# A change to a kernel

A Trainium2 kernel in raw Bass. Each change is traced through the code before it is run; then its result is given, and at the end why.

## The inputs

From the reference program:

~~~python
D_MODEL = 1024
BATCH = 1
SEQ = 256
DEPTH = 2
GRID_W = 64
CTX_LEN = 256
N_EVEN = (DEPTH + 1) // 2
N_ODD = DEPTH // 2
EPS = 1e-6
N_MOD = 6
GROUP_DIM = 64
HY_WIDTH = 3 * D_MODEL // 4
FN_WIDTH = D_MODEL - HY_WIDTH
FN_GROUPS = FN_WIDTH // GROUP_DIM
EVEN_IN = 3 * HY_WIDTH + FN_WIDTH
HY_EMB_DIM = 33
HY_FILTER_HIDDEN = 64
HY_DECAY_TARGET = 1e-2
HY_FAST_DECAY_PCT = 0.3
HY_SLOW_DECAY_PCT = 1.5
D_FF = ((8 * D_MODEL // 3 + 255) // 256) * 256
HEAD_DIM = 64
N_Q_HEADS = (D_MODEL // 2) // HEAD_DIM
N_KV_HEADS = 2
Q_PER_KV = N_Q_HEADS // N_KV_HEADS
ATT_WIDTH = N_Q_HEADS * HEAD_DIM
KV_WIDTH = N_KV_HEADS * HEAD_DIM
SC_WIDTH = D_MODEL - ATT_WIDTH
ODD_IN = ATT_WIDTH + 2 * KV_WIDTH + 3 * SC_WIDTH
WINDOW = 128
BLOCK = 128
ROPE_BASE = 10000.0
N_EXPERTS = 8
TOP_K = 2
D_FF_EXPERT = 7 * D_MODEL // 2
NEG_INF = -1e30
kernel_name = "hybrid_hyena_fnet_shortconv_swa_moe_dit"
~~~

The reference program's inputs, by name, type and shape:

~~~text
x: float32 [1, 256, 1024]
c: float32 [1, 1024]
ctx: float32 [1, 256, 1024]
c_ctx: float32 [1024]
e_ada_w: float32 [1, 1024, 6144]
e_ada_b: float32 [1, 6144]
e_norm1: float32 [1, 1024]
e_norm2: float32 [1, 1024]
e_w_in: float32 [1, 1024, 2560]
e_hy_short: float32 [1, 3, 2304]
e_hy_w1: float32 [1, 33, 64]
e_hy_b1: float32 [1, 64]
e_hy_freq: float32 [1, 64]
e_hy_w2: float32 [1, 64, 64]
e_hy_b2: float32 [1, 64]
e_hy_w3: float32 [1, 64, 1536]
e_hy_skip: float32 [1, 768]
e_w_out: float32 [1, 1024, 1024]
e_ffn_wg: float32 [1, 1024, 2816]
e_ffn_wu: float32 [1, 1024, 2816]
e_ffn_wd: float32 [1, 2816, 1024]
o_ada_w: float32 [1, 1024, 6144]
o_ada_b: float32 [1, 6144]
o_norm1: float32 [1, 1024]
o_norm2: float32 [1, 1024]
o_w_in: float32 [1, 1024, 2304]
o_q_norm: float32 [1, 64]
o_k_norm: float32 [1, 64]
o_sink: float32 [1, 8]
o_sc_conv: float32 [1, 3, 512]
o_w_out: float32 [1, 1024, 1024]
o_router_w: float32 [1, 1024, 8]
o_router_b: float32 [1, 8]
o_moe_wg: float32 [1, 8, 1024, 3584]
o_moe_wu: float32 [1, 8, 1024, 3584]
o_moe_wd: float32 [1, 8, 3584, 1024]
~~~

## The kernel

This version passes the check below. Parts that the changes do not touch are left out, as marked.

~~~python
from contextlib import ExitStack
import numpy as np
import concourse.bass as bass
from concourse import mybir
F32 = mybir.dt.float32
F32R = mybir.dt.float32r
I32 = mybir.dt.int32
ACT = mybir.ActivationFunctionType
ALU = mybir.AluOpType
AX = mybir.AxisListType
P = 128
D = 1024
KT = D // P
L = 256
T = 2 * L
EPS = 1e-6
HY = 768
HT = HY // P
HALF = HY // 2
FF_PAIRS = 2816 // 256
NEXP = 8
CHUNK = 512
NCH = 3584 // CHUNK
ROUND_BLOCKS = 6 * NCH
OVER = 3
NTAB = NEXP + OVER + 1
RAW = 6
# ... lines 28 to 40 stand in the diff
OWIN_TILES = [4, 5, 0, 1, 2, 3] + [6 + s + i for i in range(4) for s in (4, 8, 0)]
VEC = {}
def _columns():
    at = 0
# ... lines 45 to 47 left out
        VEC[name] = slice(at, at + n)
        at += n
    return at
NVEC = _columns()
# ... lines 52 to 58 left out
class Steps:
    def __init__(self, engine, sem):
        self.engine, self.sem, self.n = engine, sem, 0
    def step(self, instruction):
# ... lines 63 to 72 stand in the diff
        def sb(name, shape, dt=F32, where=ctx):
            return where.enter_context(nc.sbuf_tensor(name, shape, dt))
        def sem(name):
            return ctx.enter_context(nc.semaphore(name))
        raw = sb("raw", [P, RAW, BLK])
        whi = sb("whi", [P, SPLIT, BLK], F32R)
        wlo = sb("wlo", [P, SPLIT, BLK], F32R)
        hhi = sb("hhi", [P, KT, T], F32R)
        hlo = sb("hlo", [P, KT, T], F32R)
        vec = sb("vec", [P, NVEC])
        ident = sb("ident", [P, P])
        mean = sb("mean", [P, P])
# ... lines 85 to 91 stand in the diff
        even = ExitStack()
        kf = sb("kf", [P, 5, HY], where=even)
        dft = sb("dft", [P, 2, 512], where=even)
        start = ExitStack()
        xin = sb("xin", [P, KT, T], where=start)
        dft2 = sb("dft2", [P, 2, 256], where=start)
        decay = sb("decay", [P, 2, HY], where=start)
# ... lines 99 to 102 left out
        w3 = sb("w3", [64, 2 * HY], where=start)
        w12 = sb("w12", [64, 128], where=start)
        zt = sb("zt", [33, L], where=start)
        sarg = sb("sarg", [64, L], where=start)
        sred = sb("sred", [64, L], where=start)
        sq0 = sb("sq0", [P, 2, T], where=start)
        ssum0 = sb("ssum0", [P, T], where=start)
        rstd0 = sb("rstd0", [P, T], where=start)
# ... lines 111 to 119 left out
        res = sb("res", [P, KT, T])
        norm = ExitStack()
        sq = sb("sq", [P, 2, T], where=norm)
        ssum = sb("ssum", [P, T], where=norm)
        rstd = sb("rstd", [P, T], where=norm)
        ffn = ExitStack()
        facc = sb("facc", [P, KT, T], where=ffn)
        ahi = sb("ahi", [P, 2, T], F32R, where=ffn)
        alo = sb("alo", [P, 2, T], F32R, where=ffn)
# ... lines 129 to 199 left out
        ps = [ctx.enter_context(nc.psum_tensor(f"ps{i}", [P, 512], F32)) for i in range(8)]
        raw_loaded = [sem(f"raw_loaded{i}") for i in range(RAW)]
# ... lines 202 to 207 stand in the diff
        c_four = sem("c_four")
        c_g = sem("c_g")
# ... lines 210 to 212 left out
        c_moe = sem("c_moe")
        c_iota = sem("c_iota")
# ... lines 215 to 221 stand in the diff
        f_taps = sem("f_taps")
        f_abs = sem("f_abs")
# ... lines 224 to 230 stand in the diff
        n_root = sem("n_root")
        n_h = sem("n_h")
        n_hi = sem("n_hi")
        n_ready = sem("n_ready")
        w_ps = sem("w_ps")
# ... lines 236 to 247 left out
        x_prod = sem("x_prod")
        x_spec = sem("x_spec")
# ... lines 250 to 255 stand in the diff
        ff_lo = sem("ff_lo")
        ff_d = sem("ff_d")
        ff_added = sem("ff_added")
# ... lines 259 to 305 left out
        block = ctx.enter_context(nc.Block())
# ... lines 307 to 310 left out
        def col(name, i=0, n=1):
            at = VEC[name].start + i
            return vec[:, at:at + n]
# ... lines 314 to 318 left out
        def _(sp):
            def load(slot, uses, src, n=BLK):
                if not (isinstance(uses, int) and uses == 1):
                    sp.wait_ge(raw_free[slot], uses - 1)
# ... lines 323 to 340 stand in the diff
                load(*block_at(J_OWOUT + j), a["w_oout"][j])
# ... lines 342 to 346 left out
            sp.wait_ge(r_tab, 1)
# ... lines 348 to 355 left out
        def _(pe):
            mm = nc.tensor.matmul
            def wait_block(j, turn=0, per=0):
                slot, uses = block_at(j, turn, per)
                pe.wait_ge(raw_free[slot], uses)
            def three(dst, w, x, start, stop):
                mm(dst, w[0], x[0], start=start, stop=False)
                mm(dst, w[0], x[1], start=False, stop=False)
                return mm(dst, w[1], x[0], start=False, stop=stop)
            def hidden(k, n):
# ... lines 366 to 381 stand in the diff
                    pe.wait_ge(f_taps, 1)
                for t in range(2):
                    for side in range(2):
                        m = mm(ps[2 * side + t][:, 0:HALF], sred[:, t * P:(t + 1) * P],
                               w3[:, side * HY + h * HALF:side * HY + (h + 1) * HALF], start=True, stop=True)
                m.then_inc(f_ps, 1)
            def filter_spectrum(h):
                pe.wait_ge(f_taps, h + 1)
                tiles = ((dft, 0, hs), (dft2, P, hs), (dft, P, hs), (dft2, 0, hd), (dft, 3 * P, hd))
                for m_, (table, at, src) in enumerate(tiles):
                    n = 5 * h + m_
                    if n >= 2:
                        pe.wait_ge(f_kcopy, n - 1)
                    for k in range(2):
                        m = mm(ps[4 + n % 2][:, 0:HALF], table[:, k, at:at + P], src[:, k, :],
                               start=(k == 0), stop=(k == 1))
                    m.then_inc(f_k, 1)
# ... lines 399 to 428 stand in the diff
                    pe.wait_ge(ut_copy, c - 1)
                for s in range(4):
                    m = nc.tensor.transpose(ps[4 + c % 2][:, s * P:(s + 1) * P], u[:, c, s * P:(s + 1) * P], ident[:])
                m.then_inc(ut_ps, 1)
# ... lines 433 to 448 stand in the diff
            transpose_u(4)
            transpose_u(5)
            pe.wait_ge(c_four, 32)
            pe.wait_ge(w_free, 2 * WIN)
# ... lines 453 to 497 left out
            def project_out(j0, order, width, ready):
                for n in range(KT):
# ... lines 500 to 502 left out
                    if n >= 4:
                        pe.wait_ge(res_done, ready[0] + n - 3)
                    for i, k in enumerate(order):
                        if n == 0:
                            pe.wait_ge(m_ready, ready[1][i])
                        m = three(ps[n % 4][:, 0:width], weights(j0 + j, k * 256 + q * P), hidden(k, width),
                                  i == 0, i == KT - 1)
# ... lines 510 to 547 stand in the diff
                if y == 0:
# ... lines 549 to 553 left out
                mm(ps[4 + y % 2][:], bd64[:], qsq[:, y], start=True, stop=True).then_inc(q_ms, 1)
# ... lines 555 to 564 left out
            for n in range(2 * OWIN):
# ... lines 566 to 570 left out
                width = T if n < 2 else L
# ... lines 572 to 746 left out
        def _(act):
            def copy(dst, src, scale=1.0):
                return nc.scalar.activation(dst, src, ACT.Copy, scale=scale)
            def split(j, turn=0, per=0, n=BLK):
                slot, uses = block_at(j, turn, per)
                act.wait_ge(raw_loaded[slot], uses * 16)
                if per or j >= SPLIT:
                    act.wait_ge(used, turn * per + (j - SPLIT + 1) if per else j - SPLIT + 1)
                copy(whi[:, j % SPLIT, 0:n], raw[:, slot, 0:n]).then_inc(hi_made, 1)
            done = [0]
# ... lines 757 to 777 stand in the diff
                for m in range(5):
# ... lines 779 to 809 stand in the diff
                         ps[4 + c % 2][:].rearrange("p (s c) -> p s c", s=4)).then_inc(ut_copy, 1)
# ... lines 811 to 815 left out
            act.wait_ge(u_made, HT)
# ... lines 817 to 829 left out
            for j in range(WOUT):
                act.wait_ge(used, J_WOUT + j + 1)
                until(J_WOUT + j + 4)
            norm_act(1, res, lambda d: (res_done, d + 1), sq, rstd, T, J_FFN)
            def silu(turn):
                for q in range(2):
                    act.wait_ge(ff_lo, turn)
                    nc.scalar.activation(sil[:, q], ps[q][:], ACT.Silu).then_inc(ff_silu, 1)
            def split_a(turn):
# ... lines 839 to 860 stand in the diff
                nc.scalar.activation(rr[:], ps[4 + y % 2][:], ACT.Sqrt, bias=eps[:]).then_inc(q_root, 1)
            for n in range(2 * OWIN):
                until(min(J_OWIN + n // 2 + 3, J_MOE))
                if n < 6 or (n - 6) % 3 == 0:
                    act.wait_ge(*((used, J_OWIN + n // 2 + 1) if n % 2 else (q_ps, n // 2 + 1)))
                src = ps[n % 4]
                if n == 0:
                    nc.scalar.activation(qsq[:, 0], src[:], ACT.Square).then_inc(q_sq, 1)
# ... lines 869 to 871 left out
                elif n < 6:
                    y, at = n // 2, (n % 2) * L
# ... lines 874 to 962 left out
        def _(dve):
            vv = nc.vector
            own = Steps(dve, dve_s)
            def split(j, turn=0, per=0, n=BLK):
                slot, uses = block_at(j, turn, per)
                if slot == POOL_SLOT:
                    return
                dve.wait_ge(hi_made, turn * per + (j + 1) if per else j + 1)
                vv.tensor_tensor(wlo[:, j % SPLIT, 0:n], raw[:, slot, 0:n], whi[:, j % SPLIT, 0:n].bitcast(F32),
                                 ALU.subtract).then_inc(raw_free[slot], 1)
            done = [0]
# ... lines 974 to 983 stand in the diff
                own.step(vv.tensor_scalar(sarg[:], ps[i][0:64, 0:L], col("b1" if i == 0 else "b2")[0:64],
                                          col("freq")[0:64], ALU.add, ALU.mult))
                own.step(vv.tensor_scalar(rstd0[0:64, 0:L], sarg[:], float(1 / (2 * np.pi)), ROUND, ALU.mult, ALU.add))
                own.step(vv.tensor_scalar(rstd0[0:64, 0:L], rstd0[0:64, 0:L], ROUND, None, ALU.subtract))
                for part in TURN:
# ... lines 989 to 996 stand in the diff
                for t in range(2):
                    vv.tensor_tensor(hf[:, t], ps[t][:, 0:HALF], decay[:, t, h * HALF:(h + 1) * HALF], ALU.mult)
                    m = vv.tensor_tensor(hb[:, t], ps[2 + t][:, 0:HALF], decay[:, t, h * HALF:(h + 1) * HALF], ALU.mult)
                own.step(m)
# ... lines 1001 to 1020 stand in the diff
                def lo(d):
                    dve.wait_ge(n_hi, 8 * n + d + 1)
                    h = sqb[:, d % 2, 0:width] if full is None else full[:, d, :]
                    vv.tensor_tensor(hlo[:, d, 0:width], h, hhi[:, d, 0:width].bitcast(F32),
                                     ALU.subtract).then_inc(n_ready, 1)
                for d in range(KT):
                    h = sqb[:, d % 2, 0:width] if full is None else full[:, d, :]
                    if d >= 2:
                        dve.wait_ge(n_ready, 8 * n + d - 1)
                    own.step(vv.tensor_tensor(h, src[:, d, 0:width], rs[:, 0:width], ALU.mult))
                    for s in range(width // L):
                        m = vv.tensor_scalar(h[:, s * L:(s + 1) * L], h[:, s * L:(s + 1) * L], gain[:, n, d, s:s + 1],
                                             mod[:, shift + d, s:s + 1], ALU.mult, ALU.add)
                    m.then_inc(n_h, 1)
# ... lines 1035 to 1049 stand in the diff
                src = half(ps[n % 4][:])
                dve.wait_ge(w_mid, n - 1)
                own.step(vv.scalar_tensor_tensor(out=dst[:, :, 1:L], in0=src[:, :, 0:L - 1], scalar=col("short", tile),
                                                 in1=dst[:, :, 1:L], op0=ALU.mult, op1=ALU.add))
                vv.scalar_tensor_tensor(out=dst[:, :, 0:L - 1], in0=src[:, :, 1:L], scalar=col("short", 36 + tile),
                                        in1=dst[:, :, 0:L - 1], op0=ALU.mult, op1=ALU.add).then_inc(w_free, 1)
# ... lines 1056 to 1061 stand in the diff
                                 ALU.subtract).then_inc(m_ready, 1)
            def products(i):
                dve.wait_ge(x_ps, i + 1)
                dve.wait_ge(m_ps, i + 2)
                at = slice(i * P, (i + 1) * P)
# ... lines 1067 to 1103 left out
            def add_down(turn, last):
                for d in range(KT):
                    if d < KT - 1:
                        dve.wait_ge(ff_d, turn * 7 + d + 1)
# ... lines 1108 to 1114 stand in the diff
                    dve.wait_ge(ff_silu, turn * 2 + (q + 1))
                    vv.tensor_tensor(sil[:, q], sil[:, q], ps[2 + q][:], ALU.mult).then_inc(ff_a, 1)
# ... lines 1117 to 1133 stand in the diff
                    m = vv.scalar_tensor_tensor(out=res[:, d, s * L:(s + 1) * L], in0=facc[:, d, s * L:(s + 1) * L],
                                                scalar=emod[:, 40 + d, s:s + 1], in1=res[:, d, s * L:(s + 1) * L],
                                                op0=ALU.mult, op1=ALU.add)
                m.then_inc(res_done, 1)
# ... lines 1138 to 1145 left out
            def qk_turn(y):
# ... lines 1147 to 1159 left out
                else:
                    for g in range(2):
                        rows = slice(64 * g, 64 * g + 64)
# ... lines 1163 to 1171 left out
            for n in range(2 * OWIN):
                until(min(J_OWIN + n // 2 + 3, J_MOE))
                i, kind = (n - 6) // 3, (n - 6) % 3
# ... lines 1175 to 1348 left out
        def _(pool):
            gp = nc.gpsimd
            def split(j, turn=0, per=0, n=BLK):
                slot, uses = block_at(j, turn, per)
                if slot != POOL_SLOT:
                    return
                pool.wait_ge(hi_made, turn * per + (j + 1) if per else j + 1)
                gp.tensor_tensor(wlo[:, j % SPLIT, 0:n], raw[:, slot, 0:n], whi[:, j % SPLIT, 0:n].bitcast(F32),
                                 ALU.subtract).then_inc(raw_free[slot], 1)
            done = [0]
# ... lines 1359 to 1365 stand in the diff
                    pool.wait_ge(n_sq, 8 * n + d + 1)
                    if d > 1:
                        pool.wait_ge(n_sum, 7 * n + d - 1)
                    first = sqb[:, 0, 0:width] if d == 1 else s[:, 0:width]
# ... lines 1370 to 1381 stand in the diff
                pool.wait_ge(x_prod, i + 1)
                gp.tensor_tensor(tmp[:, 0], tmp[:, 0], tmp[:, 1], ALU.subtract)
                gp.tensor_tensor(tmp[:, 2], tmp[:, 2], tmp[:, 3], ALU.add).then_inc(x_spec, 1)
            until(J_WOUT + 3)
            pool.wait_ge(m_ready, 8)
            pool.dma_start(res[:], a["xt"].rearrange("(k p) t -> p k t", p=P)).then_inc(c_res, 16)
            until(J_FFN)
            sums(1, sq, ssum, T)
# ... lines 1390 to 1400 stand in the diff
            gp.memset(kpad[:], 0.0).then_inc(zeroed, 1)
            gp.memset(vpad[:], 0.0).then_inc(zeroed, 1)
            for src, dst in ((a["c_rope"], rope[:]), (a["c_sq"][2], rot[:]), (a["c_sq"][3], bd64[:])):
                pool.dma_start(dst, src).then_inc(c_odd, 16)
# ... lines 1405 to 1426 left out
def tables():
# ... lines 1428 to 1437 left out
    rows = lambda x: np.ascontiguousarray(
# ... lines 1439 to 1454 left out
    decay = np.exp(-pos[:, None] * deltas[None])
# ... lines 1456 to 1458 left out
    turn = place * freq[:, None]
# ... lines 1460 to 1480 left out
def column_tiles(w):
    n = w.shape[1] // 256
    return w.reshape(KT, P, n, 256).transpose(2, 1, 0, 3).reshape(n, P, BLK)
def by_tiles(w, order, axis):
    tiles = np.split(w, w.shape[axis] // P, axis)
    return np.concatenate([tiles[i] for i in order], axis)
def vectors(x):
# ... lines 1488 to 1490 left out
    def cols(a):
# ... lines 1492 to 1506 left out
def layout(x):
    a = {k: np.ascontiguousarray(v, dtype=np.float32) for k, v in tables().items()}
    a["c_vec"] = vectors(x)
    a["xt"] = np.concatenate([x["x"][0].T, x["ctx"][0].T], 1)
    a["c_w12"] = np.zeros((64, P), np.float32)
# ... lines 1512 to 1527 stand in the diff
    a["w_oin"] = column_tiles(by_tiles(w, OWIN_TILES, 1))
# ... lines 1529 to 1531 left out
    gate, up = (x[n][0].reshape(NEXP, 2, 4, P, NCH, CHUNK).transpose(4, 0, 1, 3, 2, 5)
                for n in ("o_moe_wg", "o_moe_wu"))
    down = x["o_moe_wd"][0].reshape(NEXP, NCH, 2, 2, P, D).transpose(1, 0, 2, 4, 3, 5)
# ... lines 1535 to 1554 left out
~~~

## The check

Each version is built for the chip and then run in the instruction-level simulator with its race detector on. The run must end, and the outputs must be finite and agree with the reference within bounds. A version can fail by a data race, a semaphore race, a deadlock, NaN or inf, wrong values, a read of memory that it has not written, or a refusal by the build. The simulator fills memory that was never written with NaN and refuses most reads of bytes that still belong to an earlier tile.

## Change 1, to the kernel above

~~~diff
--- before.py
+++ after.py
@@ -28,13 +28,17 @@
 SPLIT = 3
 BLK = 2048
 POOL_SLOT = 5
-ADA_BLOCKS = 48
-WIN, WOUT, FFN = 10, 4, 6 * FF_PAIRS
+ADA, WIN, WOUT = 24, 10, 4
+EARLY = 4
 OWIN, OWOUT = 9, 4
-J_WIN = 0
-J_WOUT = J_WIN + WIN
+FFN_BODY = ["gate", "mod0", "down", "mod1", "up", "mod2"]
+FFN_KINDS = ["gate", "mod0", "mod1", "up", "mod2"] + (FF_PAIRS - 1) * FFN_BODY + ["down", "mod0", "mod1", "mod2"]
+MOD_TILES = {"mod0": range(0, 3), "mod1": range(3, 6), "mod2": range(6, 8)}
+J_WOUT = ADA + WIN
 J_FFN = J_WOUT + WOUT
-J_OWIN = J_FFN + FFN
+J_BODY = J_FFN + 5
+J_TAIL = J_BODY + 6 * (FF_PAIRS - 1)
+J_OWIN = J_FFN + len(FFN_KINDS)
 J_OWOUT = J_OWIN + OWIN
 J_MOE = J_OWOUT + OWOUT
 WIN_TILES = [18, 19] + [s + 2 * i + a for i in range(3) for s in (6, 12, 0) for a in range(2)]
@@ -63,10 +67,16 @@
         instruction.then_inc(self.sem, 1)
         self.n += 1
         self.engine.wait_ge(self.sem, self.n)
+def win_at(b):
+    return 2 * EARLY + 3 * b if b < 8 else 2 * EARLY + 24 + (b - 8)
+def ada_at(c):
+    return 2 * c if c < EARLY else win_at(c - EARLY) + 1
+def width_of(j):
+    kind = FFN_KINDS[j - J_FFN] if J_FFN <= j < J_OWIN else ""
+    return len(MOD_TILES[kind]) * CHUNK if kind in MOD_TILES else BLK
 def block_at(j, turn=0, per=0):
-    b = ADA_BLOCKS + j
-    uses = b // RAW + 1
-    return b % RAW, (uses + turn * (per // RAW) if per else uses)
+    uses = j // RAW + 1
+    return j % RAW, (uses + turn * (per // RAW) if per else uses)
 def build(nc, a, out):
     ctx = ExitStack()
     with ctx:
@@ -85,7 +95,10 @@
         emod = sb("emod", [P, 48, 2])
         omod = sb("omod", [P, 48, 2])
         gain = sb("gain", [P, 4, KT, 2])
-        scond = sb("scond", [P, 16])
+        scond = sb("scond", [P, KT, 2])
+        sc4 = sb("sc4", [P, KT, 4], F32R)
+        rows = sb("rows", [4, 2, CHUNK])
+        pick = sb("pick", [4, 2])
         eps = sb("eps", [P, 1])
         ones = sb("ones", [P, 1])
         il1 = sb("il1", [P, HT])
@@ -202,6 +215,7 @@
         raw_free = [sem(f"raw_free{i}") for i in range(RAW)]
         hi_made = sem("hi_made")
         used = sem("used")
+        c_vec = sem("c_vec")
         c_even = sem("c_even")
         c_x = sem("c_x")
         c_filt = sem("c_filt")
@@ -215,7 +229,6 @@
         setup = sem("setup")
         zeroed = sem("zeroed")
         silu_c = sem("silu_c")
-        mods = sem("mods")
         f_ps = sem("f_ps")
         f_arg = sem("f_arg")
         f_sin = sem("f_sin")
@@ -224,7 +237,6 @@
         f_k = sem("f_k")
         f_kcopy = sem("f_kcopy")
         f_l1 = sem("f_l1")
-        f_il1 = sem("f_il1")
         n_sq = sem("n_sq")
         n_sum = sem("n_sum")
         n_mean = sem("n_mean")
@@ -250,6 +262,11 @@
         skips = sem("skips")
         o_ps = sem("o_ps")
         res_done = sem("res_done")
+        act_s = sem("act_s")
+        rows_made = sem("rows_made")
+        cols_made = sem("cols_made")
+        emod_made = sem("emod_made")
+        oa_read = sem("oa_read")
         ff_silu = sem("ff_silu")
         ff_a = sem("ff_a")
         ff_hi = sem("ff_hi")
@@ -323,18 +340,25 @@
                 sp.dma_start(raw[:, slot, 0:n], src).then_inc(raw_loaded[slot], 16)
             def at(src, i):
                 return src[bass.ds(i, 1)].rearrange("a p n -> p (a n)")
-            for s in range(RAW):
-                load(s, 1, a["w_ada"][s])
-            with sp.Fori(1, ADA_BLOCKS // RAW) as r:
-                for s in range(RAW):
-                    load(s, r + 1, at(a["w_ada"], r * RAW + s))
-            for j in range(WIN):
-                load(*block_at(J_WIN + j), a["w_in"][j])
+            for j in range(2 * EARLY):
+                load(*block_at(j), a["w_ada"][j])
+            for b in range(WIN):
+                load(*block_at(win_at(b)), a["w_in"][b])
+                if EARLY + b < ADA // 2:
+                    for h in range(2):
+                        load(*block_at(ada_at(EARLY + b) + h), a["w_ada"][2 * (EARLY + b) + h])
             for j in range(WOUT):
                 load(*block_at(J_WOUT + j), a["w_out"][j])
-            with sp.Fori(0, FF_PAIRS) as r:
-                for s in range(6):
-                    load(*block_at(J_FFN + s, r, 6), at(a["w_ffn"], r * 6 + s), BLK // 2)
+            def load_ffn(j, src, turn=0, per=0):
+                n = width_of(j)
+                load(*block_at(j, turn, per), src[:, 0:n], n)
+            for j in range(J_FFN, J_BODY):
+                load_ffn(j, a["w_ffn"][j - J_FFN])
+            with sp.Fori(0, FF_PAIRS - 1) as r:
+                for x in range(6):
+                    load_ffn(J_BODY + x, at(a["w_ffn"], r * 6 + (J_BODY - J_FFN + x)), r, 6)
+            for j in range(J_TAIL, J_OWIN):
+                load_ffn(j, a["w_ffn"][j - J_FFN])
             for j in range(OWIN):
                 load(*block_at(J_OWIN + j), a["w_oin"][j])
             for j in range(OWOUT):
@@ -366,16 +390,30 @@
                 return hhi[:, k, 0:n], hlo[:, k, 0:n]
             def weights(j, at):
                 return whi[:, j % SPLIT, at:at + P], wlo[:, j % SPLIT, at:at + P]
-            def modulation(r0, r1, bank=7, first=0):
-                with pe.Fori(r0, r1) as r:
-                    for s in range(RAW):
-                        pe.wait_ge(raw_loaded[s], (r + 1) * 16)
-                        for q in range(2):
-                            dst = ps[bank][:, bass.ds(r * 24 + ((s * 2 + q) * 2 - first * 24), 2)]
-                            for k in range(KT):
-                                m = mm(dst, raw[:, s, k * 256 + q * P:k * 256 + q * P + P],
-                                       scond[:, 2 * k:2 * k + 2], start=(k == 0), stop=(k == KT - 1))
-                        m.then_inc(raw_free[s], 1)
+            def modulation(j, tiles, bank, turn=0, per=0):
+                wait_block(j, turn, per)
+                for i, k in enumerate(tiles):
+                    at = slice(i * CHUNK, (i + 1) * CHUNK)
+                    mm(ps[bank][0:4, :], sc4[:, k, :], whi[:, j % SPLIT, at], start=(k == 0), stop=False)
+                    m = mm(ps[bank][0:4, :], sc4[:, k, :], wlo[:, j % SPLIT, at], start=False, stop=(k == KT - 1))
+                m.then_inc(used, 1)
+            def even_modulation(c):
+                if c:
+                    pe.wait_ge(rows_made, c)
+                for h in range(2):
+                    modulation(ada_at(c) + h, range(4 * h, 4 * h + 4), 6)
+            def to_columns(bank, at, buf, made):
+                pe.wait_ge(rows_made, made)
+                for q in range(4):
+                    m = mm(ps[bank][:, at + 2 * q:at + 2 * q + 2], rows[:, buf, q * P:(q + 1) * P], pick[:],
+                           start=True, stop=True)
+                m.then_inc(cols_made, 1)
+            def even_columns(c):
+                if c == 0:
+                    pe.wait_ge(setup, 3)
+                if c == EARLY:
+                    pe.wait_ge(emod_made, 1)
+                to_columns(7, 8 * c, c % 2, c + 1)
             def filter_taps(h):
                 pe.wait_ge(f_sin, 2)
                 if h:
@@ -399,30 +437,34 @@
                 pe.wait_ge(f_abs, h + 1)
                 for c in range(3):
                     for i, src in enumerate((hf, hf, hb, hb)):
-                        m = mm(ps[6][:, 3 * h + c:3 * h + c + 1], src[:, i % 2, c * P:(c + 1) * P], ones[:],
+                        at = 4 * ADA + 3 * h + c
+                        m = mm(ps[7][:, at:at + 1], src[:, i % 2, c * P:(c + 1) * P], ones[:],
                                start=(i == 0), stop=(i == 3))
                 m.then_inc(f_l1, 1)
-            pe.wait_ge(c_filt, 16 * 6)
+            pe.wait_ge(c_filt, 16 * 2)
             mm(ps[0][0:64, 0:L], w12[0:33, 0:64], zt[:], start=True, stop=True).then_inc(f_ps, 1)
             pe.wait_ge(silu_c, 1)
-            modulation(0, 1)
+            even_modulation(0)
             pe.wait_ge(f_sin, 1)
             mm(ps[1][0:64, 0:L], w12[0:64, 64:128], sred[:], start=True, stop=True).then_inc(f_ps, 1)
-            modulation(1, 2)
+            even_modulation(1)
+            even_columns(0)
+            pe.wait_ge(c_filt, 16 * 6)
             filter_taps(0)
-            modulation(2, 3)
-            pe.wait_ge(setup, 1)
+            even_modulation(2)
+            even_columns(1)
             filter_spectrum(0)
             filter_taps(1)
-            modulation(3, 4)
+            even_modulation(3)
+            even_columns(2)
             filter_spectrum(1)
             def norm_mean(n, s, width):
                 pe.wait_ge(n_sum, 7 * n + 7)
                 if n == 0:
-                    pe.wait_ge(f_il1, 1)
-                mm(ps[6][:, 0:width], mean[:], s[:, 0:width], start=True, stop=True).then_inc(n_mean, 1)
+                    pe.wait_ge(f_kcopy, 10)
+                mm(ps[6 if n else 5][:, 0:width], mean[:], s[:, 0:width], start=True, stop=True).then_inc(n_mean, 1)
             norm_mean(0, ssum0, T)
-            modulation(4, 8, 3, 4)
+            even_columns(3)
             def transpose_u(c):
                 pe.wait_ge(u_made, c + 1)
                 if c >= 2:
@@ -433,16 +475,18 @@
             for n in range(2 * WIN):
                 j, q = n // 2, n % 2
                 if q == 0:
-                    wait_block(J_WIN + j)
+                    wait_block(win_at(j))
                 if n >= 4:
                     pe.wait_ge(w_free, n - 3)
-                if n == 3:
-                    pe.wait_ge(mods, 1)
                 for k in range(KT):
                     if n == 0:
                         pe.wait_ge(n_ready, k + 1)
-                    m = three(ps[n % 4][:], weights(J_WIN + j, k * 256 + q * P), hidden(k, T), k == 0, k == KT - 1)
+                    m = three(ps[n % 4][:], weights(win_at(j), k * 256 + q * P), hidden(k, T), k == 0, k == KT - 1)
                 m.then_inc(used if q else w_ps, 1)
+                if q and EARLY + j < ADA // 2:
+                    even_modulation(EARLY + j)
+                if q and 1 <= j <= ADA // 2 - EARLY:
+                    even_columns(EARLY + j - 1)
                 if n >= 9 and (n - 9) % 6 == 0:
                     transpose_u((n - 9) // 3)
                     transpose_u((n - 9) // 3 + 1)
@@ -510,38 +554,52 @@
                     m.then_inc(used if q else o_ps, 1)
             project_out(J_WOUT, (6, 7, 0, 1, 2, 3, 4, 5), T, (0, range(1, 9)))
             norm_mean(1, ssum, T)
-            def ffn_in(first, bank, free, turn, pair, per):
-                for h in range(2):
-                    j = first + h
-                    wait_block(j, turn, per)
-                    if h == 0 and free is not None:
-                        pe.wait_ge(free, 2 * pair)
-                    for q in range(2):
-                        for kk in range(4):
-                            k = 4 * h + kk
-                            if free is None and bank == 0 and q == 0:
-                                pe.wait_ge(n_ready, 8 + k + 1)
-                            m = three(ps[bank + q][:], weights(j, kk * 256 + q * P), hidden(k, T),
-                                      k == 0, k == KT - 1)
-                    m.then_inc(used, 1)
-            def ffn_down(first, turn, pair, per):
-                wait_block(first, turn, per)
-                wait_block(first + 1, turn, per)
+            def ffn_in(j, bank, free, turn, pair, per):
+                wait_block(j, turn, per)
+                if free is not None:
+                    pe.wait_ge(free, 2 * pair)
+                for q in range(2):
+                    for k in range(KT):
+                        if free is None and bank == 0 and q == 0:
+                            pe.wait_ge(n_ready, 8 + k + 1)
+                        m = three(ps[bank + q][:], weights(j, k * 256 + q * P), hidden(k, T), k == 0, k == KT - 1)
+                m.then_inc(used, 1)
+            def ffn_down(j, turn, pair, per):
+                wait_block(j, turn, per)
                 pe.wait_ge(ff_lo, 2 * pair + 2)
                 for d in range(KT):
-                    pe.wait_ge(ff_added, 8 * pair + d + 1)
-                    m0 = three(ps[4 + d % 4][:], weights(first, d * P), (ahi[:, 0], alo[:, 0]), True, False)
-                    m = three(ps[4 + d % 4][:], weights(first + 1, d * P), (ahi[:, 1], alo[:, 1]), False, True)
-                    if d == KT - 1:
-                        m0.then_inc(used, 1)
+                    if d == 2:
+                        pe.wait_ge(oa_read, pair + 1)
+                    pe.wait_ge(ff_added, 8 * pair + (d + 2 if d >= 3 else 4))
+                    three(ps[4 + d % 3][:], weights(j, d * P), (ahi[:, 0], alo[:, 0]), True, False)
+                    m = three(ps[4 + d % 3][:], weights(j, D + d * P), (ahi[:, 1], alo[:, 1]), False, True)
                     m.then_inc(used if d == KT - 1 else ff_d, 1)
+            def odd_columns(pair):
+                pe.wait_ge(ff_added, 8 * pair + 4)
+                to_columns(6, 0, 0, pair + (ADA // 2 + 1))
+            def odd_modulation(j, kind, turn=0, per=0):
+                modulation(j, MOD_TILES[kind], 7, turn, per)
             ffn_in(J_FFN, 0, None, 0, 0, 0)
-            ffn_in(J_FFN + 2, 2, None, 0, 0, 0)
+            pe.wait_ge(emod_made, 2)
+            odd_modulation(J_FFN + 1, "mod0")
+            odd_modulation(J_FFN + 2, "mod1")
+            ffn_in(J_FFN + 3, 2, None, 0, 0, 0)
+            odd_modulation(J_FFN + 4, "mod2")
             with pe.Fori(0, FF_PAIRS - 1) as r:
-                ffn_in(J_FFN + 4, 0, ff_silu, r, r + 1, 6)
-                ffn_down(J_FFN + 6, r, r, 6)
-                ffn_in(J_FFN + 8, 2, ff_a, r, r + 1, 6)
-            ffn_down(J_FFN + FFN - 2, 0, FF_PAIRS - 1, 0)
+                ffn_in(J_BODY, 0, ff_silu, r, r + 1, 6)
+                odd_columns(r)
+                odd_modulation(J_BODY + 1, "mod0", r, 6)
+                ffn_down(J_BODY + 2, r, r, 6)
+                odd_modulation(J_BODY + 3, "mod1", r, 6)
+                ffn_in(J_BODY + 4, 2, ff_a, r, r + 1, 6)
+                odd_modulation(J_BODY + 5, "mod2", r, 6)
+            odd_columns(FF_PAIRS - 1)
+            ffn_down(J_TAIL, 0, FF_PAIRS - 1, 0)
+            odd_modulation(J_TAIL + 1, "mod0")
+            odd_modulation(J_TAIL + 2, "mod1")
+            odd_modulation(J_TAIL + 3, "mod2")
+            odd_columns(FF_PAIRS)
+            pe.wait_ge(oa_read, FF_PAIRS + 1)
             norm_mean(2, ssum, T)
             def qk_square(y):
                 pe.wait_ge(q_sq, 1 if y == 0 else 1 + 2 * y)
@@ -757,21 +815,34 @@
             def until(j_end):
                 while done[0] < j_end:
                     j = done[0]
-                    split(j, n=BLK // 2 if J_FFN <= j < J_OWIN else BLK)
+                    split(j, n=width_of(j))
                     done[0] += 1
-            for src, dst in ((a["c_vec"], vec[:]), (a["c_sq"][0], ident[:]), (a["c_sq"][1], mean[:])):
+            act.dma_start(vec[:], a["c_vec"]).then_inc(c_vec, 16)
+            for src, dst in ((a["c_z"], zt[:]), (a["c_w12"], w12[:])):
+                act.dma_start(dst, src).then_inc(c_filt, 16)
+            for src, dst in ((a["c_sq"][0], ident[:]), (a["c_sq"][1], mean[:])):
                 act.dma_start(dst, src).then_inc(c_even, 16)
-            for src, dst in ((a["c_z"], zt[:]), (a["c_w12"], w12[:]), (a["c_w3"], w3[:])):
-                act.dma_start(dst, src).then_inc(c_filt, 16)
-            for src, dst in ((a["c_decay"], decay[:]), (a["c_dft"], dft[:]), (a["c_dft2"], dft2[:])):
+            for src, dst in ((a["c_w3"], w3[:]), (a["c_decay"], decay[:])):
                 act.dma_start(dst, src).then_inc(c_filt, 16)
             act.dma_start(xin[:], a["xt"].rearrange("(k p) t -> p k t", p=P)).then_inc(c_x, 16)
-            act.wait_ge(c_even, 48)
-            nc.scalar.activation(scond[:], col("cond", 0, 16), ACT.Silu).then_inc(silu_c, 1)
-            for i in range(2):
+            for src, dst in ((a["c_dft"], dft[:]), (a["c_dft2"], dft2[:])):
+                act.dma_start(dst, src).then_inc(c_filt, 16)
+            act.wait_ge(c_vec, 16)
+            nc.scalar.activation(scond[:], col("cond", 0, 16).rearrange("p (k c) -> p k c", c=2),
+                                 ACT.Silu).then_inc(act_s, 1)
+            act.wait_ge(act_s, 1)
+            copy(sc4[:, :, 0:2], scond[:]).then_inc(act_s, 1)
+            def copy_rows(bank, buf, block, cols):
+                act.wait_ge(used, block)
+                if cols is not None:
+                    act.wait_ge(cols_made, cols)
+                copy(rows[:, buf], ps[bank][0:4, :]).then_inc(rows_made, 1)
+            def even_rows(c):
+                copy_rows(6, c % 2, ada_at(c) + 2, c - 1 if c >= 2 else None)
+            def filter_sine(i):
                 act.wait_ge(f_arg, i + 1)
                 nc.scalar.activation(sred[:], sarg[:], ACT.Sin).then_inc(f_sin, 1)
-            for h in range(2):
+            def filter_out(h):
                 act.wait_ge(f_taps, h + 1)
                 nc.scalar.activation(hf[:], hf[:], ACT.Abs)
                 nc.scalar.activation(hb[:], hb[:], ACT.Abs).then_inc(f_abs, 1)
@@ -779,31 +850,57 @@
                     act.wait_ge(f_k, 5 * h + m + 1)
                     copy(kf[:, m, h * HALF:(h + 1) * HALF], ps[4 + (5 * h + m) % 2][:, 0:HALF]).then_inc(f_kcopy, 1)
             def norm_act(n, src, ready, sqb, rs, width, h_free, full=None):
+                norm_squares(n, src, ready, sqb, width)
+                norm_scale(n, sqb, rs, width, h_free, full)
+            def norm_squares(n, src, ready, sqb, width):
                 for d in range(KT):
                     act.wait_ge(*ready(d))
                     if d >= 2:
                         act.wait_ge(n_sum, 7 * n + max(1, d - 2))
                     nc.scalar.activation(sqb[:, d % 2, 0:width], src[:, d, 0:width], ACT.Square).then_inc(n_sq, 1)
+            def norm_scale(n, sqb, rs, width, h_free, full=None):
                 act.wait_ge(n_mean, n + 1)
-                nc.scalar.activation(rs[:, 0:width], ps[6][:, 0:width], ACT.Sqrt, bias=eps[:]).then_inc(n_root, 1)
+                nc.scalar.activation(rs[:, 0:width], ps[6 if n else 5][:, 0:width], ACT.Sqrt,
+                                     bias=eps[:]).then_inc(n_root, 1)
                 act.wait_ge(used, h_free) if h_free else None
                 for d in range(KT):
                     act.wait_ge(n_h, 8 * n + d + 1)
                     h = sqb[:, d % 2, 0:width] if full is None else full[:, d, :]
                     copy(hhi[:, d, 0:width], h).then_inc(n_hi, 1)
+            until(1)
+            filter_sine(0)
+            until(3)
+            even_rows(0)
+            until(4)
+            filter_sine(1)
+            until(5)
+            even_rows(1)
+            until(7)
+            norm_squares(0, xin, lambda d: (c_x, 16), sq0, T)
+            even_rows(2)
+            filter_out(0)
+            until(8)
+            even_rows(3)
+            filter_out(1)
             act.wait_ge(setup, 2)
-            norm_act(0, xin, lambda d: (c_x, 16), sq0, rstd0, T, 0)
+            norm_scale(0, sq0, rstd0, T, 0)
             for n, tile in enumerate(WIN_TILES):
-                until(J_WIN + n // 2 + 3)
-                act.wait_ge(*((used, n // 2 + 1) if n % 2 else (w_ps, n // 2 + 1)))
+                until(win_at(n // 2) + 3)
+                act.wait_ge(*((used, win_at(n // 2) + 1) if n % 2 else (w_ps, n // 2 + 1)))
                 if n < 2:
                     copy(fnt[:, n], ps[n % 4][:]).then_inc(w_free, 1)
+                    if n:
+                        until(win_at(0) + 5)
+                        even_rows(EARLY)
                     continue
                 i, kind, q = (n - 2) // 6, (n - 2) % 6 // 2, n % 2
                 dst = (tmp[:, q], tmp[:, 2 + q], x0c[:, 2 * i + q])[kind]
                 if kind < 2 and i:
                     act.wait_ge(u_made, 2 * i)
                 nc.scalar.activation(dst, ps[n % 4][:], ACT.Identity, scale=col("short", 18 + tile)).then_inc(w_mid, 1)
+                if n % 2 and EARLY + n // 2 < ADA // 2:
+                    until(win_at(n // 2) + 5)
+                    even_rows(EARLY + n // 2)
                 def copy_u(c):
                     act.wait_ge(ut_ps, c + 1)
                     copy(utok[:, :, c * P:(c + 1) * P],
@@ -839,22 +936,30 @@
                 for q in range(2):
                     act.wait_ge(ff_a, turn + q + 1)
                     copy(ahi[:, q], sil[:, q]).then_inc(ff_hi, 1)
-            until(J_FFN + 4)
-            act.wait_ge(used, J_FFN + 2)
+            def odd_rows(pair, block):
+                copy_rows(7, 0, block, pair + ADA // 2)
+            until(J_FFN + 3)
+            act.wait_ge(used, J_FFN + 1)
             silu(0)
             until(J_FFN + 6)
+            act.wait_ge(used, J_FFN + 4)
             split_a(0)
+            until(J_FFN + 7)
             with act.Fori(0, FF_PAIRS - 1) as r:
-                for x in range(2, 5):
-                    split(J_FFN + 4 + x, r, 6, BLK // 2)
-                act.wait_ge(used, r * 6 + (J_FFN + 6))
+                odd_rows(r, r * 6 + J_BODY)
+                for x in range(2, 4):
+                    split(J_BODY + x, r, 6, width_of(J_BODY + x))
+                act.wait_ge(used, r * 6 + (J_BODY + 1))
                 silu(r * 2 + 2)
-                for x in range(5, 8):
-                    split(J_FFN + 4 + x, r, 6, BLK // 2)
+                for x in range(4, 8):
+                    split(J_BODY + x, r, 6, width_of(J_BODY + x))
                 split_a(r * 2 + 2)
-            done[0] = J_FFN + FFN
+            odd_rows(FF_PAIRS - 1, J_TAIL)
+            done[0] = J_TAIL + 2
+            until(J_OWIN)
+            odd_rows(FF_PAIRS, J_OWIN)
             until(J_OWIN + 1)
-            norm_act(2, res, lambda d: (res_done, 8 + d + 1), sq, rstd, T, J_FFN + FFN - 2)
+            norm_act(2, res, lambda d: (res_done, 8 + d + 1), sq, rstd, T, J_TAIL + 1)
             def qk_root(y):
                 act.wait_ge(q_ms, y + 1)
                 act.wait_ge(q_n, y) if y else None
@@ -974,10 +1079,9 @@
             def until(j_end):
                 while done[0] < j_end:
                     j = done[0]
-                    split(j, n=BLK // 2 if J_FFN <= j < J_OWIN else BLK)
+                    split(j, n=width_of(j))
                     done[0] += 1
-            dve.wait_ge(c_even, 48)
-            for i in range(2):
+            def filter_argument(i):
                 dve.wait_ge(f_ps, i + 1)
                 if i:
                     dve.wait_ge(f_sin, 1)
@@ -989,8 +1093,7 @@
                     own.step(vv.scalar_tensor_tensor(out=sarg[:], in0=rstd0[0:64, 0:L], scalar=-part, in1=sarg[:],
                                                      op0=ALU.mult, op1=ALU.add))
                 vv.tensor_scalar(sarg[:], sarg[:], 3.1415925, -3.1415925, ALU.min, ALU.max).then_inc(f_arg, 1)
-            dve.wait_ge(c_filt, 16 * 6)
-            for h in range(2):
+            def filter_taps(h):
                 dve.wait_ge(f_ps, 3 + h)
                 if h:
                     dve.wait_ge(f_l1, 1)
@@ -1001,20 +1104,28 @@
                 own.step(vv.memset(hb[0:1, 0, :], 0.0))
                 vv.tensor_tensor(hs[:], hf[:], hb[:], ALU.add)
                 vv.tensor_tensor(hd[:], hf[:], hb[:], ALU.subtract).then_inc(f_taps, 1)
-            dve.wait_ge(f_l1, 2)
-            vv.reciprocal(il1[:], ps[6][:, 0:HT]).then_inc(f_il1, 1)
-            def modulations(mod, bank, bias, norms, g, done=None):
-                dst = mod[:]
-                own.step(vv.tensor_tensor(dst, ps[bank][:, 0:96].rearrange("p (t c) -> p t c", c=2),
-                                          col(bias, 0, 48).unsqueeze(2).to_broadcast([P, 48, 2]), ALU.add))
-                for i in range(2):
-                    m = vv.scalar_tensor_tensor(out=gain[:, g + i], in0=mod[:, 8 + 24 * i:16 + 24 * i, :], scalar=1.0,
-                                                in1=col(norms[i], 0, 8).unsqueeze(2).to_broadcast([P, 8, 2]),
-                                                op0=ALU.add, op1=ALU.mult)
-                if done is None:
-                    own.step(m)
-                else:
-                    m.then_inc(done, 1)
+            dve.wait_ge(c_vec, 16)
+            dve.wait_ge(act_s, 2)
+            vv.tensor_tensor(sc4[:, :, 2:4], scond[:], sc4[:, :, 0:2].bitcast(F32), ALU.subtract).then_inc(silu_c, 1)
+            filter_argument(0)
+            until(3)
+            dve.wait_ge(c_even, 32)
+            vv.tensor_tensor(pick[:], ident[0:4, 0:2], ident[0:4, 2:4], ALU.add).then_inc(setup, 1)
+            filter_argument(1)
+            until(5)
+            dve.wait_ge(c_filt, 16 * 6)
+            filter_taps(0)
+            until(7)
+            filter_taps(1)
+            until(8)
+            def gains(mod, i, norm, g):
+                own.step(vv.scalar_tensor_tensor(out=gain[:, g + i], in0=mod[:, 8 + 24 * i:16 + 24 * i, :], scalar=1.0,
+                                                 in1=col(norm, 0, 8).unsqueeze(2).to_broadcast([P, 8, 2]),
+                                                 op0=ALU.add, op1=ALU.mult))
+            def even_mod(t0, t1):
+                own.step(vv.tensor_tensor(emod[:, t0:t1], ps[7][:, 2 * t0:2 * t1].rearrange("p (t c) -> p t c", c=2),
+                                          col("e_ada_b", t0, t1 - t0).unsqueeze(2).to_broadcast([P, t1 - t0, 2]),
+                                          ALU.add))
             def norm_dve(n, src, sqb, rs, width, mod, shift, full=None):
                 dve.wait_ge(n_root, n + 1)
                 own.step(vv.reciprocal(rs[:, 0:width], rs[:, 0:width]))
@@ -1035,15 +1146,17 @@
                     if d:
                         lo(d - 1)
                 lo(KT - 1)
-            dve.wait_ge(raw_free[RAW - 1], 4)
-            modulations(emod, 7, "e_ada_b", ("e_norm1", "e_norm2"), 0)
+            dve.wait_ge(cols_made, EARLY)
+            even_mod(0, 4 * EARLY)
+            dve.wait_ge(f_l1, 2)
+            vv.reciprocal(il1[:], ps[7][:, 4 * ADA:4 * ADA + HT]).then_inc(emod_made, 1)
+            gains(emod, 0, "e_norm1", 0)
             norm_dve(0, xin, sq0, rstd0, T, emod, 0)
-            dve.wait_ge(raw_free[RAW - 1], 8)
-            modulations(omod, 3, "o_ada_b", ("o_norm1", "o_norm2"), 2, mods)
-            dve.wait_ge(mods, 1)
             for n, tile in enumerate(WIN_TILES):
-                until(J_WIN + n // 2 + 3)
+                until(win_at(n // 2) + 3)
                 if n < 2:
+                    if n:
+                        until(win_at(0) + 5)
                     continue
                 i, kind, q = (n - 2) // 6, (n - 2) % 6 // 2, n % 2
                 dst = half((tmp[:, q], tmp[:, 2 + q], x0c[:, 2 * i + q])[kind])
@@ -1056,6 +1169,12 @@
                 if kind == 1:
                     dve.wait_ge(w_free, n + 1)
                     vv.tensor_tensor(u[:, 2 * i + q], tmp[:, q], tmp[:, 2 + q], ALU.mult).then_inc(u_made, 1)
+                if n % 2 and EARLY + n // 2 < ADA // 2:
+                    until(win_at(n // 2) + 5)
+            dve.wait_ge(cols_made, ADA // 2)
+            even_mod(4 * EARLY, 2 * ADA)
+            vv.engine_nop().then_inc(emod_made, 1)
+            gains(emod, 1, "e_norm2", 0)
             for q in range(2):
                 dve.wait_ge(m_hi, q + 1)
                 vv.tensor_tensor(hlo[:, HT + q], ps[4 + q][:], hhi[:, HT + q].bitcast(F32),
@@ -1108,7 +1227,7 @@
                     else:
                         dve.wait_ge(used, last)
                     dve.wait_ge(ff_added, turn * 8 + (d + 1))
-                    vv.tensor_tensor(facc[:, d], facc[:, d], ps[4 + d % 4][:], ALU.add).then_inc(ff_added, 1)
+                    vv.tensor_tensor(facc[:, d], facc[:, d], ps[4 + d % 3][:], ALU.add).then_inc(ff_added, 1)
             def activate(turn, last):
                 dve.wait_ge(used, last)
                 for q in range(2):
@@ -1117,17 +1236,32 @@
                 for q in range(2):
                     dve.wait_ge(ff_hi, turn * 2 + (q + 1))
                     vv.tensor_tensor(alo[:, q], sil[:, q], ahi[:, q].bitcast(F32), ALU.subtract).then_inc(ff_lo, 1)
+            def odd_modulation(unit):
+                dve.wait_ge(cols_made, unit + (ADA // 2 + 1))
+                bias = vec[:, bass.ds(unit * 4 + VEC["o_ada_b"].start, 4)]
+                vv.tensor_tensor(omod[:, bass.ds(unit * 4, 4), :], ps[6][:, 0:8].rearrange("p (t c) -> p t c", c=2),
+                                 bias.unsqueeze(2).to_broadcast([P, 4, 2]), ALU.add).then_inc(oa_read, 1)
             until(J_FFN + 6)
             activate(0, J_FFN + 4)
+            until(J_FFN + 7)
             with dve.Fori(0, FF_PAIRS - 1) as r:
-                for x in range(2, 5):
-                    split(J_FFN + 4 + x, r, 6, BLK // 2)
-                add_down(r, r * 6 + (J_FFN + 8))
-                for x in range(5, 8):
-                    split(J_FFN + 4 + x, r, 6, BLK // 2)
-                activate(r + 1, r * 6 + (J_FFN + 10))
-            done[0] = J_FFN + FFN
-            add_down(FF_PAIRS - 1, J_FFN + FFN)
+                for x in range(2, 4):
+                    split(J_BODY + x, r, 6, width_of(J_BODY + x))
+                odd_modulation(r)
+                add_down(r, r * 6 + (J_BODY + 3))
+                for x in range(4, 7):
+                    split(J_BODY + x, r, 6, width_of(J_BODY + x))
+                activate(r + 1, r * 6 + (J_BODY + 5))
+                split(J_BODY + 7, r, 6, width_of(J_BODY + 7))
+            odd_modulation(FF_PAIRS - 1)
+            done[0] = J_TAIL + 2
+            until(J_TAIL + 3)
+            add_down(FF_PAIRS - 1, J_TAIL + 1)
+            until(J_OWIN)
+            odd_modulation(FF_PAIRS)
+            dve.wait_ge(oa_read, FF_PAIRS + 1)
+            gains(omod, 0, "o_norm1", 2)
+            gains(omod, 1, "o_norm2", 2)
             for d in range(KT):
                 dve.wait_ge(ff_added, 4 + 8 * FF_PAIRS) if d == 0 else None
                 for s in range(2):
@@ -1359,7 +1493,7 @@
             def until(j_end):
                 while done[0] < j_end:
                     j = done[0]
-                    split(j, n=BLK // 2 if J_FFN <= j < J_OWIN else BLK)
+                    split(j, n=width_of(j))
                     done[0] += 1
             def sums(n, sqb, s, width):
                 for d in range(1, KT):
@@ -1370,12 +1504,13 @@
                     gp.tensor_tensor(s[:, 0:width], first, sqb[:, d % 2, 0:width], ALU.add).then_inc(n_sum, 1)
             gp.memset(ones[:], 1.0).then_inc(setup, 1)
             gp.memset(eps[:], EPS).then_inc(setup, 1)
+            until(6)
             sums(0, sq0, ssum0, T)
             pool.wait_ge(n_ready, KT)
             pool.wait_ge(f_kcopy, 10)
             pool.dma_start(tabs[:], a["c_four"]).then_inc(c_four, 16)
             pool.dma_start(bdft[:], a["c_bdft"]).then_inc(c_four, 16)
-            until(J_WIN + WIN)
+            until(J_WOUT)
             pool.wait_ge(m_ps, 2)
             pool.dma_start(tabs[:], a["c_inv"]).then_inc(c_g, 16)
             for i in range(HT):
@@ -1390,11 +1525,11 @@
             pool.wait_ge(m_ready, 8)
             for i in range(4):
                 gp.memset(facc[:, 2 * i:2 * i + 2], 0.0).then_inc(ff_added, 1)
-            until(J_FFN + 6)
+            until(J_FFN + 7)
             with pool.Fori(0, FF_PAIRS - 1) as r:
                 for x in range(2, 8):
-                    split(J_FFN + 4 + x, r, 6, BLK // 2)
-            done[0] = J_FFN + FFN
+                    split(J_BODY + x, r, 6, width_of(J_BODY + x))
+            done[0] = J_TAIL + 2
             until(J_OWIN + 1)
             sums(2, sq, ssum, T)
             pool.wait_ge(res_done, 16)
@@ -1512,16 +1647,16 @@
     a["c_w12"][0:33, 0:64] = x["e_hy_w1"][0]
     a["c_w12"][:, 64:] = x["e_hy_w2"][0]
     a["c_w3"] = x["e_hy_w3"][0]
-    a["w_ada"] = np.concatenate([column_tiles(x["e_ada_w"][0]), column_tiles(x["o_ada_w"][0])])
+    a["w_ada"] = x["e_ada_w"][0].reshape(2, 4, P, ADA // 2, CHUNK).transpose(3, 0, 2, 1, 4).reshape(ADA, P, BLK)
     a["w_in"] = column_tiles(by_tiles(x["e_w_in"][0], WIN_TILES, 1))
     a["w_out"] = column_tiles(x["e_w_out"][0])
-    gate, up = (x[n][0].reshape(2, 4, P, FF_PAIRS, 256).transpose(3, 0, 2, 1, 4).reshape(FF_PAIRS, 2, P, 1024)
-                for n in ("e_ffn_wg", "e_ffn_wu"))
-    down = x["e_ffn_wd"][0].reshape(FF_PAIRS, 2, P, D)
-    order = [gate[0], up[0]]
-    for i in range(1, FF_PAIRS):
-        order += [gate[i], down[i - 1], up[i]]
-    a["w_ffn"] = np.concatenate(order + [down[FF_PAIRS - 1]])
+    parts = {"gate": column_tiles(x["e_ffn_wg"][0]), "up": column_tiles(x["e_ffn_wu"][0]),
+             "down": x["e_ffn_wd"][0].reshape(FF_PAIRS, 2, P, D).transpose(0, 2, 1, 3).reshape(FF_PAIRS, P, BLK)}
+    mod = x["o_ada_w"][0].reshape(KT, P, ADA // 2, CHUNK).transpose(2, 1, 0, 3)
+    for kind, k in MOD_TILES.items():
+        parts[kind] = np.zeros((ADA // 2, P, BLK), np.float32)
+        parts[kind][:, :, 0:len(k) * CHUNK] = mod[:, :, k.start:k.stop].reshape(ADA // 2, P, -1)
+    a["w_ffn"] = np.stack([parts[kind][FFN_KINDS[:j].count(kind)] for j, kind in enumerate(FFN_KINDS)])
     w = x["o_w_in"][0]
     heads = np.split(w[:, 0:512], 8, 1)
     w = np.concatenate([heads[h] for h in HEADS] + [w[:, 512:]], 1)
~~~

### Trace

1. The diff, in order.
- Constants: FFN becomes a list of kinds (5 + 60 + 4 = 69 blocks); ADA = 24, so J_WOUT = 34, J_FFN = 38, J_BODY = 43, J_TAIL = 103, J_OWIN = 107.
- Helpers win_at, ada_at, width_of; block_at loses its offset.
- Buffers: scond [P,8,2], sc4 F32R [P,8,4], rows [4,2,512], pick [4,2].
- Semaphores: c_vec, act_s, rows_made, cols_made, emod_made, oa_read added; mods and f_il1 removed.
- SP loads reordered. PE: modulation through whi/wlo into bank 6 (even) or 7 (odd), columns into bank 7 (even) or 6 (odd), L1 sums into bank 7, first norm mean into bank 5, FFN down on banks 4 to 6.
- ACT, DVE and Pool: splits interleaved, row copies, gains split up.
- Host: w_ada and w_ffn layouts.

2. Block order. win_at(0..7) = 8, 11, ..., 29 and win_at(8), win_at(9) = 32, 33. ada_at(0..3) = 0, 2, 4, 6; ada_at(4) = 9, up to ada_at(11) = 30. SP loads 0 to 7, then 8, 9, 10, 11, and so on: b = 7 gives 29, 30, 31, then 32, 33. Every j appears once, in order. FFN_KINDS is 5 + 10·6 + 4 = 69, and J_BODY to J_TAIL is 60. Gate count is 1 + 10 = 11; down 10 + 1 = 11; up 1 + 10 = 11; each mod 1 + 10 + 1 = 12 = ADA/2. J_OWIN changes the phase of later slots: the old base was 48 + 14 + 66 = 128, so J_MOE had b = 48 + 10 + 4 + 66 + 13 = 141, 141 mod 6 = 3; now J_MOE = 107 + 13 = 120, 120 mod 6 = 0. Both go through block_at, as do the shown calls. In SPLIT phase, the old J_MOE = 93 and the new 120 are both 0 mod 3. The MoE code is left out.

3. PE order against `used`. Each block adds one, and the ACT wait for split j is used >= j − 2. PE order: blocks 0,1; 2,3; 4,5; 6,7; then WIN 8, 9,10, 11, and so on. FFN: gate 38, mod0 39, mod1 40, up 41, mod2 42; body 43 gate, 44 mod0, 45 down, 46 mod1, 47 up, 48 mod2. Each yields exactly one `used`; ffn_down increments used only at d = 7. Consistent.

4. Start-up. ACT loads, silu, sc4 hi, until(1), filter_sine(0) waiting on f_arg 1. DVE makes sc4 lo, then filter_argument(0) needs f_ps 1, which PE gives after c_filt 32. Is a partial c_filt count ambiguous? c_filt receives six DMAs in total: z, w12, w3, decay, dft, dft2, all issued by ACT without a wait between them. `pe.wait_ge(c_filt, 16 * 2)` is meant for zt and w12. The Trainium skill's DMA page states that two DMAs in flight sharing one semaphore let a threshold pass early, because a later DMA's increments fill the count, and that completion is not FIFO per issuing engine. Four later DMAs add to c_filt with nothing between them. So 32 can be reached by increments from w3 or decay while zt or w12 has not landed.

5. Does anything order these? The lines are `act.dma_start(dst, src).then_inc(c_filt, 16)` for zt and w12, then c_sq on c_even, then w3 and decay on c_filt. Between them stands no `act.wait_ge`. On the PE side the first wait on c_filt is the 32. The old code waited for 16·6, the full total. The new form is a wait that different increments can meet, followed by a matmul reading w12 and zt that no completed count guards. Is it closed by a later wait? `pe.wait_ge(c_filt, 16 * 6)` comes after the read. It is not closed.

6. Other shared counts. c_even waits 32 of two DMAs, complete; c_vec 16 of one; c_x one. The DVE `c_filt, 16 * 6` is complete. `setup` receives Pool's memsets ones and eps and DVE's pick. ACT `setup, 2` reads eps while three increments exist: ones, eps, pick. Ones and eps are on Pool; pick is on DVE. Pick plus ones meets 2 before eps. Is eps ordered otherwise? ACT reads eps in norm_scale after n_mean 1, which needs n_sum 7, Pool's adds issued after the eps memset. Pool's queue is FIFO, but the GPSIMD page says its cores are not barriered, though an instruction's completion joins all eight. The data is thus plausibly ordered, but the wait itself is ambiguous. PE `setup, 3` is the full total, covering ones and pick.

7. Even modulation banks. even_modulation(c) waits rows_made c; ACT copies bank 6 after used >= ada_at(c) + 2. Rows buffer c % 2 is rewritten after cols_made c − 1, the columns of c − 2. PE issues even_columns(c − 1) after even_modulation(c), which waits rows_made c. Copy for c = 2 needs cols_made 1, from even_columns(0), issued before modulation 2. Fine. For c = 4: even_modulation(4) after WIN block 0 waits rows_made 4; even_rows(4) needs cols_made 3, issued. even_columns(4) comes at j = 1, after even_modulation(5) waits rows_made 5. Last: j = 8 calls even_columns(11). Fine. even_columns(4) waits emod_made 1, so DVE's reads of bank 7 precede it.

8. Bank 7 on the start-up path: columns and L1 sums come from PE, and DVE reads after cols_made 4 and f_l1 2. PE's next bank 7 write waits emod_made. Each column group is start and stop in one matmul, and the L1 groups run consecutively, so first_mm clearing does no harm. Bank 5 mean waits f_kcopy 10; ACT reads it, and WIN transposes to bank 5 come after n_ready.

9. FFN banks. ffn_down d uses bank 4 + d % 3, with ff_added 4 for d < 3 and d + 2 beyond: d = 3 waits 8·pair + 5, the d = 0 add. Bank 6 at d = 2 waits oa_read. odd_columns(r) waits ff_added 8r + 4, all prior adds. odd_rows(r) waits used r·6 + 43, which follows mod2 42. PE mod0 of pair r + 1 overwrites bank 7 after odd_columns waited rows_made r + 13. Closed. FFN splits: until(43 + 2) before the loop, then x from 2 to 7; done = 105. In tail, ACT's until(107) waits used up to 104; closed.

10. Operands: matmul with sc4[:, k, :] 4 columns and F32R moving 512; rows by pick contracts 4 partitions in F32. sc4 columns 2:4 sit in free space and `pick` sums hi and lo rows from ident[0:4], on the same partitions. Legal. rows reads PSUM partitions 0 to 3. emod_made's engine_nop follows a step wait.

11. Forecast: the firmest fault is the partial wait on c_filt, with `setup` at 2 beside it. Both hold on every schedule as structure: increments of several unordered producers can meet one wait. A race detector would name the semaphore before values go wrong, so a semaphore race is expected; a data race on zt or w12 is the runner-up.

Verdict before the run: it fails with a semaphore race (chance of passing: 8 in 100).

### Result

The version failed with a semaphore race.

~~~text
SemaphoreRace: PE (I-982) waits for semaphore $117 c_filt >= 32, which can be met by Activation (I-5147) (incremented it to 16), Activation (I-5148) (incremented it to 32) and also by Activation (I-5154) (incremented it to 80), Activation (I-5155) (incremented it to 96): on hardware the wait may pass after either.
~~~

## Trying a fix

Steps 4 and 5 found it: PE's `c_filt >= 32` is meant for zt and w12 (I-5147, I-5148), but I-5154 and I-5155 can meet it. Those two need their own semaphore. Step 6's `setup, 2` needs 3, because DVE's pick counts too.

~~~diff
--- before.py
+++ after.py
@@ -220,4 +220,5 @@
         c_x = sem("c_x")
         c_filt = sem("c_filt")
+        c_first = sem("c_first")
         c_four = sem("c_four")
         c_g = sem("c_g")
@@ -442,5 +443,5 @@
                                start=(i == 0), stop=(i == 3))
                 m.then_inc(f_l1, 1)
-            pe.wait_ge(c_filt, 16 * 2)
+            pe.wait_ge(c_first, 16 * 2)
             mm(ps[0][0:64, 0:L], w12[0:33, 0:64], zt[:], start=True, stop=True).then_inc(f_ps, 1)
             pe.wait_ge(silu_c, 1)
@@ -450,5 +451,5 @@
             even_modulation(1)
             even_columns(0)
-            pe.wait_ge(c_filt, 16 * 6)
+            pe.wait_ge(c_filt, 16 * 4)
             filter_taps(0)
             even_modulation(2)
@@ -820,5 +821,5 @@
             act.dma_start(vec[:], a["c_vec"]).then_inc(c_vec, 16)
             for src, dst in ((a["c_z"], zt[:]), (a["c_w12"], w12[:])):
-                act.dma_start(dst, src).then_inc(c_filt, 16)
+                act.dma_start(dst, src).then_inc(c_first, 16)
             for src, dst in ((a["c_sq"][0], ident[:]), (a["c_sq"][1], mean[:])):
                 act.dma_start(dst, src).then_inc(c_even, 16)
@@ -883,5 +884,5 @@
             even_rows(3)
             filter_out(1)
-            act.wait_ge(setup, 2)
+            act.wait_ge(setup, 3)
             norm_scale(0, sq0, rstd0, T, 0)
             for n, tile in enumerate(WIN_TILES):
@@ -1114,5 +1115,5 @@
             filter_argument(1)
             until(5)
-            dve.wait_ge(c_filt, 16 * 6)
+            dve.wait_ge(c_filt, 16 * 4)
             filter_taps(0)
             until(7)
~~~

Each patched wait now asks for the full total of its semaphore: 32 from two DMAs, 64 from the four left on `c_filt`, and 3 on `setup`. The last cannot deadlock, since ACT has already passed `filter_sine(1)`, which follows DVE's pick. The risks are one more semaphore, a left-out wait on either old count, and a later race in the large FFN rearrangement that the first message hid. Chance of passing: 72 in 100.

The patched version passed the check.

The run bears out the split of the six copies. Each patched wait asks for a full total, so the patch cures the race and gives up no overlap. "Step 6's `setup, 2` needs 3" is false: ACT passes `filter_out(0)` first, which stands behind PE's `pe.wait_ge(setup, 3)`, so that hunk adds no order. The run tested no hunk alone, and the patched version was not run on a chip.

## Why change 1 failed

The Trainium skill's DMA page gives the rule: DMAs in flight that share a semaphore can let a partial threshold pass early, and issuing from one engine gives no FIFO completion. Before the change PE's first wait on `c_filt` was `16 * 6`, the full total, which left no later copy to fill the count. By that page a chip could read stale operands too; not run.

The trace in hindsight. The forecast was right, by the right cause. Steps 4 and 5 decided it.

Step 6 is false where it says of `setup, 2` "the wait itself is ambiguous". ACT reaches that wait after `filter_out(0)`, which needs `f_taps` 1. DVE gives that after `f_ps` 3, and PE gives that after `pe.wait_ge(setup, 3)`, which stands in `even_columns(0)`. All three increments have therefore landed before ACT waits, under 2 as under 3. The try took this error over from the step.

Step 11 repeats it, "with `setup` at 2 beside it", and its "Both hold on every schedule" is true of `c_filt` alone.

Step 7 is also false for c = 4, where it has PE issue the columns of c − 1 after `even_modulation(c)`: `even_columns(3)` stands before the WIN loop and `even_modulation(4)` inside it. Its conclusion holds all the same.

To carry over. When a wait on a semaphore shared by several DMAs in flight is lowered from the full total to a part, check whether later DMAs can supply that part. Before calling another partial wait ambiguous, follow the waiting engine's earlier waits to see whether all increments already precede it.
